# A change to a kernel

A Trainium2 kernel in raw Bass. Each change is traced through the code before it is run; then its result is given, and at the end why.

## The inputs

From the reference program:

~~~python
D_MODEL = 1024
BATCH = 1
SEQ = 512
DEPTH = 1
CHUNK = 64
Q_BLOCK = 128
MEM_LEN = 256
MIX_WIDTH = D_MODEL
FOX_WIDTH = MIX_WIDTH // 2
FOX_HEAD_DIM = 64
FOX_HEADS = FOX_WIDTH // FOX_HEAD_DIM
GLA_WIDTH = MIX_WIDTH - FOX_WIDTH
GLA_HEADS = 4
GLA_VALUE_DIM = GLA_WIDTH // GLA_HEADS
GLA_KEY_DIM = GLA_VALUE_DIM // 2
GLA_KEY_WIDTH = GLA_HEADS * GLA_KEY_DIM
GLA_GATE_RANK = 16
GLA_TAU = 16.0
XATTN_HEADS = 4
XATTN_HEAD_DIM = D_MODEL // XATTN_HEADS
D_FF = 4 * D_MODEL
EPS = 1e-6
IN_SIZES = (FOX_WIDTH, FOX_WIDTH, FOX_WIDTH, FOX_HEADS,
            GLA_KEY_WIDTH, GLA_KEY_WIDTH, GLA_WIDTH, GLA_GATE_RANK, GLA_WIDTH)
IN_WIDTH = sum(IN_SIZES)
HEAD_DIM = 64
DA_HEADS = 8
DA_V_DIM = 2 * HEAD_DIM
NSA_HEADS = 16
NSA_GROUPS = 2
NSA_HPG = NSA_HEADS // NSA_GROUPS
CMP_BLOCK = 32
CMP_STRIDE = 16
CMP_HIDDEN = 256
SLC_BLOCK = 64
SLC_TOPN = 16
WIN = 512
SLC_Q_BLOCK = 64
D_FF_2 = 2816
ROPE_THETA = 10000.0
NEG_INF = -1e30
FORCE_SCORE = 1e9
NSA_GATE_W = 3 * NSA_HEADS
def setup_inputs(seed=0):
    out = dict(first_inputs(seed))
    for name, value in second_inputs(seed + 1).items():
        if name != "x":
            out[name + "_2"] = value
    return out
def setup_inputs(seed=0):
    import zlib
    import numpy as np
    out = dict(_drawn_inputs(seed))
    spreads = {}
    factors = {'norm_mix_g': 2.891,
     'fox_b_f': 3.05,
     'fox_q_norm_g': 8.0,
     'fox_k_norm_g': 8.0,
     'gla_b_gate': 8.0,
     'gla_out_norm_g': 6.88,
     'norm_xattn_g': 8.0,
     'norm_mem_g': 8.0,
     'xattn_q_norm_g': 8.0,
     'xattn_k_norm_g': 8.0,
     'norm_mlp_g': 3.374,
     'ffn1_norm_2': 4.391,
     'mix_norm_2': 3.837,
     'da_head_norm_2': 35.056,
     'cmp_pos_2': 24.956,
     'ffn2_norm_2': 13.514}
    for name, (base, spread) in spreads.items():
        noise = np.random.default_rng([zlib.crc32(name.encode()), seed]).standard_normal(out[name].shape)
        drawn = base * np.exp(spread * noise) if base else spread * noise
        out[name] = __import__('jax').numpy.asarray(drawn.astype(out[name].dtype))
    for name, factor in factors.items():
        out[name] = (out[name] * factor).astype(out[name].dtype)
    return out
~~~

## The kernel

This version passes the check below. Parts that the changes do not touch are left out, as marked.

~~~python
from contextlib import ExitStack
import numpy as np
import concourse.bass as bass
from concourse import mybir
ALU = mybir.AluOpType
ACT = mybir.ActivationFunctionType
F32 = mybir.dt.float32
F32R = mybir.dt.float32r
AX = mybir.AxisListType
PART = 128
T, M, D = 512, 256, 1024
KT = D // PART
PC = 256
QT = T // PART
HALF = 64
D_FF, D_FF2 = 4096, 2816
CMP_L, CMP_S = 32, 16
NCMP = (T - CMP_L) // CMP_S + 1
EPS = 1e-6
NEG = -1e30
BIG = 3e38
LAM_INIT = 0.8 - 0.6
FOX, GLA_KW, GLA_VW = 512, 256, 512
# ... lines 24 to 31 left out
P0, at = {}, 0
# ... lines 33 to 36 left out
    P0[name_] = at
    at += count_
PANELS = at
# ... lines 40 to 46 left out
NROWS = at
CAUSAL_GROUPS = []
# ... lines 49 to 52 left out
NG, NG_XA, NG_NS = len(CAUSAL_GROUPS), 4, 2 + 2 * len(CAUSAL_GROUPS)
CKEY = 32
UINIT = 8
# ... lines 56 to 59 left out
FINIT = 4
# ... lines 61 to 66 left out
NORM = {"mix": 0, "mem": 1, "xattn": 2, "mlp": 3, "ffn1": 4, "mix2": 5, "ffn2": 6, "final": 7}
def constants():
    p = np.arange(PART)
    parts, where, at = [], {}, 0
    def put(name, a):
        nonlocal at
        a = np.asarray(a, np.float32).reshape(PART, -1)
        where[name] = at
        at += a.shape[1]
        parts.append(a)
# ... lines 77 to 87 left out
    put("chunk", np.tile(np.arange(T)[None, :] % HALF != 0, (PART, 1)))
# ... lines 89 to 107 left out
CONSTS, CAT = constants()
N_ROW_LOADS = len(ROWS) + 2
def build(nc, d, out):
    ctx = ExitStack()
    with ctx:
        def sb(name, shape, dt=F32):
            return ctx.enter_context(nc.sbuf_tensor(name, shape, dt))
        def sem(name):
            return ctx.enter_context(nc.semaphore(name))
# ... lines 117 to 122 left out
        wh = sb("wh", [PART, 2, KT, PC], F32R)
        wl = sb("wl", [PART, 2, KT, PC], F32R)
        cst = sb("cst", [PART, CONSTS.shape[1]])
# ... lines 126 to 136 left out
        AW = 16512
        arena = sb("arena", [PART, AW])
        class Arena:
            def __init__(self, at=0):
                self.at = at
            def __call__(self, *shape):
                n = int(np.prod(shape))
                assert self.at + n <= AW, (self.at, n)
                v = arena[:, self.at:self.at + n]
                self.at += n
                if len(shape) == 2:
                    v = v.rearrange("p (a b) -> p a b", a=shape[0])
                elif len(shape) == 3:
                    v = v.rearrange("p (a b c) -> p a b c", a=shape[0], b=shape[1])
                return v
        memT = arena[:, AW - KT * M:].rearrange("p (k t) -> p k t", k=KT)
        def bank(name):
            return ctx.enter_context(nc.psum_tensor(name, [PART, 512], F32))
        pl = [bank("lin0"), bank("lin1")]
        ps = [bank("score0"), bank("score1")]
        pt = [bank("turned0"), bank("turned1")]
        po = [bank("mix0"), bank("mix1")]
        def c_(name, n, rows=PART):
            return cst[0:rows, CAT[name]:CAT[name] + n]
        ident = c_("ident", PART)
        ones = c_("ones", PART)
        eps = c_("eps", 1)
        def gcol(name, k):
            return gT[:, ROWS[name] + k:ROWS[name] + k + 1]
# ... lines 166 to 168 left out
        lin_done = sem("lin_done")
        lin_freed = [sem("lin_freed0"), sem("lin_freed1")]
# ... lines 171 to 185 left out
        cb_f, cb_hi, cb_lo, cb_o, cb_k = (sem("cb_" + n) for n in ("f", "hi", "lo", "o", "k"))
        kd = sem("kd")
        vt_t, vt_c = sem("vt_t"), sem("vt_c")
# ... lines 189 to 192 left out
        A = Arena()
        x_in, mem_in, rows_in, lp_in = A(QT, D), A(M // PART, D), A(PART), A(4, HALF)
        A = Arena()
# ... lines 196 to 199 left out
        A = Arena()
        SM, PB, PTs = A(2, T), A(2, T), A(2, T)
        att_end = A.at
        A = Arena(att_end)
# ... lines 204 to 208 left out
        H_sq, H_std, H_rs = SM, PB, PTs
        assert A.at <= AW - KT * M
        A = Arena()
        G_z, G_e = A(2, T), A(2, T)
        G_b = A(2, T)
        G_dec = A(2, T // HALF)
        G_qk, G_ke, G_v, G_r = A(4, T), A(2, T), A(QT, GLA_VW), A(4, T)
        G_qs, G_ks, G_es, G_vs = A(2, PART), A(2, PART), A(2, PART), A(GLA_VW)
        G_kn, G_at, G_S = A(2, PART), A(2, 2, HALF), A(2, PART)
        G_O = arena[:, 0:QT * GLA_VW].rearrange("p (t n) -> p t n", t=QT)
        assert A.at <= AW - KT * M
        G_lr = [x[0:16, KT - 1, :] for x in (ah, al)]
        A = Arena(att_end)
        C_on, C_q = A(2, QT, M), A(4, T)
        C_Q, C_K = A(KT, T), A(KT, M)
        assert A.at <= AW - KT * M
        C_V = A(2, D)
        C_rs = PTs
        C_sq, C_std = C_on[:, 0].rearrange("p a b -> p (a b)").rearrange("p (a b) -> p a b", a=2), C_q
        A = Arena(N_end)
        E_t, E_u = A(2, T), A(2, T)
        A = Arena(att_end)
        D_on, D_q, D_k = A(2, QT, PART), A(4, T), A(2, T)
        D_raw, D_t = A(4, T), A(2, T)
        D_V, D_g = A(QT, PC), A(2, T)
        A = Arena(att_end)
        S_on, S_qr, S_q = A(2, QT, PART), A(2, T), A(4, T)
        S_mg = A(KT, T)
        S_kd = A(2, 2, T)
        S_v = A(2, QT, PART)
        S_gate = A(QT, 48)
        S_gs = A(QT, 12)
        S_kc, S_vc = A(2, 2 * CKEY), A(2, 4, HALF)
        S_w2k, S_w2v = A(2, PART), A(2, HALF)
        S_h1 = A(2, 2, 2 * NCMP)
        S_gT = A(T)
        S_vT = S_on.rearrange("p a t n -> p a (t n)")
        assert A.at <= AW, A.at
        S_sg = PB
        S_x2 = S_q
        S_bf = SM
        S_kr = PTs
        S_kraw = PB
        B_h, B_l = ([x[:, 2 * a:2 * a + 2, :].rearrange("p a b -> p (a b)")[:, 0:16 * 2 * NCMP].rearrange("p (j g n) -> p j g n", j=16, g=2)
                     for a in range(2)] for x in (ah, al))
        def tiles(w):
            return w.rearrange("(q p) n -> p q n", p=PART)
        w_in, w_in2 = tiles(d["w_in"]), tiles(d["w_in_2"][0])
        w_out, w_out2 = tiles(d["w_out"]), tiles(d["w_out_2"][0])
        xwq, xwkv, xwo = tiles(d["xattn_wq"]), tiles(d["xattn_wkv"]), tiles(d["xattn_wo"])
        mw1, mw2 = tiles(d["mlp_w1"]), tiles(d["mlp_w2"])
        ffw = {n: tuple(tiles(d[f"{n}_{w}_2"][0]) for w in ("w1", "w3", "w2")) for n in ("ffn1", "ffn2")}
        wda, wns = tiles(d["w_proj_da_2"][0]), tiles(d["w_proj_nsa_2"][0])
        cw1 = [tiles(d["cmp_w1_2"][0, a]) for a in range(2)]
        block = ctx.enter_context(nc.Block())
        @block.sync
        def _(sp):
            sp.dma_start(cst[:], d["consts"]).then_inc(ld_const, 16)
            sp.dma_start(x_in, d["x"][0].rearrange("(t p) n -> p t n", p=PART)).then_inc(ld_x, 16)
            n_rows = 0
            for name, r in ROWS.items():
                v = d[name]
                if name in ("fox_q_norm_g", "fox_k_norm_g"):
                    for a in range(2):
                        sp.dma_start(rows_in[r:r + 1, a * HALF:(a + 1) * HALF], v.rearrange("(a n) -> a n", a=1)).then_inc(ld_rows, 16)
                        n_rows += 1
                    continue
                if name == "cmp_pos_2":
                    v = v[0].rearrange("v (j b) e -> (v j) (b e)", b=2)
                elif name == "da_head_norm_2":
                    v = v[0]
                elif len(v.shape) == 2:
                    v = v[0].rearrange("(k p) -> k p", p=PART)
# ... lines 282 to 290 left out
            def load(p, s, src):
                if not (isinstance(p, int) and p < 2):
                    sp.wait_ge(conv_done, p - 1)
                    sp.sem_inc(go_sp, 1)
                sp.dma_start(raw[:, s, 0:src.shape[1], 0:src.shape[2]], src).then_inc(raw_in[s], 16)
            def run(p0, n, w, col, rows=KT):
                if n <= 2:
                    for j in range(n):
                        load(p0 + j, (p0 + j) % 2, w[:, 0:rows, col + j * PC:col + (j + 1) * PC])
                    return
                with sp.Fori(0, n // 2) as i:
                    for j in range(2):
                        load(i * 2 + (p0 + j), (p0 + j) % 2, w[:, 0:rows, bass.ds(i * (2 * PC) + (col + j * PC), PC)])
# ... lines 304 to 343 left out
            def alternate(p0, wa, ca, wb):
                with sp.Fori(0, 4) as i:
                    load(i * 2 + p0, p0 % 2, wa[:, :, bass.ds(i * PC + ca, PC)])
                    load(i * 2 + (p0 + 1), (p0 + 1) % 2, wb[:, :, bass.ds(i * PC, PC)])
# ... lines 348 to 368 left out
        def _(pool):
# ... lines 370 to 372 left out
            def cut(p, s):
                pool.wait_ge(raw_in[s], landed(p, s))
                if not (isinstance(p, int) and p < 2):
                    pool.wait_ge(lin_done, p * 2 - 2)
                nc.gpsimd.tensor_tensor(wh[:, s], raw[:, s], one, ALU.mult).then_inc(hi_done, 1)
                pool.wait_ge(hi_done, p + 1)
                nc.gpsimd.tensor_tensor(wl[:, s], raw[:, s], wh[:, s].bitcast(F32), ALU.subtract).then_inc(conv_done, 1)
            def landed(p, s):
                if isinstance(p, int):
                    return 16 * (p // 2 + 1 + (s == small % 2 and p >= small))
                return p * 8 + (16 + 16 * (s == small % 2) - 8 * s)
# ... lines 384 to 393 left out
        def _(pe):
# ... lines 395 to 398 left out
            pe.sem_inc(gl_i, 2)
            def product(o, w, x, first, last):
                nc.tensor.matmul(o, w[0], x[0], start=first, stop=False)
                nc.tensor.matmul(o, w[0], x[1], start=False, stop=False)
                return nc.tensor.matmul(o, w[1], x[0], start=False, stop=last)
            def begin(p, c):
                if not (isinstance(p, int) and p == 0):
                    pe.wait_ge(lin_freed[c], p)
            def panel_t(p, s, act, n=T, kt=KT, m=PART, each=None, paired=False):
                pe.wait_ge(conv_done, p + 1)
                if paired:
                    begin(p, 0)
                    begin(p, 1)
                    for k in range(kt):
                        each(k)
                        for c in range(2):
                            cols = slice(c * PART, (c + 1) * PART)
                            mm = product(pl[c][:, 0:n], (wh[:, s, k, cols], wl[:, s, k, cols]), (act[0][:, k, 0:n], act[1][:, k, 0:n]), k == 0, k == kt - 1)
                            if k == kt - 1:
                                mm.then_inc(lin_done, 1)
                    return
                for c in range(2):
                    begin(p, c)
                    mc = m if isinstance(m, int) else m[c]
                    for k in range(kt):
# ... lines 424 to 426 left out
                        mm = product(pl[c][0:mc, 0:n], (wh[:, s, k, cols], wl[:, s, k, cols]),
                                     (act[0][:, k, 0:n], act[1][:, k, 0:n]), k == 0, k == kt - 1)
                    mm.then_inc(lin_done, 1)
            def panel_n(p, s, act, cols=(0, PC), tiles_=((0, 1), (2, 3)), only=None, between=None):
                pe.wait_ge(conv_done, p + 1)
                for c in range(2) if only is None else (only,):
# ... lines 433 to 436 left out
                    for j, t in enumerate(tiles_[c]):
                        for k in range(KT):
                            tok = slice(t * PART, (t + 1) * PART)
                            mm = product(pl[c][:, j * n:(j + 1) * n], (act[0][:, k, tok], act[1][:, k, tok]),
                                         (wh[:, s, k, cols[0]:cols[1]], wl[:, s, k, cols[0]:cols[1]]), k == 0, k == KT - 1)
                    mm.then_inc(lin_done, 1)
            X, Y = (xh, xl), (ah, al)
            def normed(call):
                return lambda k: pe.wait_ge(nm_lo, 8 * NORM[call] + k + 1)
            def mean(call, n=T):
                pe.wait_ge(nm_ac, 7 * NORM[call] + 7)
                if NORM[call]:
                    pe.wait_ge(nm_std, NORM[call])
                nc.tensor.matmul(po[0][:, 0:n], ones, N_acc[:, 0:n], start=True, stop=True).then_inc(nm_mm, 1)
            def groups(U, gs):
                n = len(gs)
# ... lines 453 to 475 left out
            def width(g):
                return sum(u["nk"] for u in g)
            def causal_groups(q, k, v, dv):
                gs = []
                for group in CAUSAL_GROUPS:
                    g = []
                    for n, (pr, a, t, col) in enumerate(group):
                        nk = (t + 1) * PART
                        g.append(dict(qk=[(q(pr, a, slice(t * PART, nk)), k(pr, a, nk))], col=col, nk=nk,
                                      pv=[(n * dv, dv, [col + b * PART for b in range(t + 1)], [v(pr, a, b) for b in range(t + 1)])]))
                    gs.append(g)
                return gs
            def turn_back(F, src, at=0):
                f = at % 2
                pe.wait_ge(fin_read, F - 1)
                for t in range(QT):
                    mm = nc.tensor.transpose(pt[f][:, t * PART:(t + 1) * PART], src[:, t, :], ident)
                mm.then_inc(fin_t, 1)
            pe.wait_ge(ld_const, 16)
            pe.wait_ge(ld_rows, 16 * N_ROW_LOADS)
            nc.tensor.transpose(pt[0][:, 0:NROWS], rows_in[0:NROWS, :], cst[0:NROWS, CAT["ident"]:CAT["ident"] + NROWS]).then_inc(st_t, 1)
            pe.wait_ge(ld_x, 16)
            for g in range(1, 17):
# ... lines 499 to 508 left out
            def head_sums(j, tile_sq, lhs):
                if j >= 2:
                    pe.wait_ge(hn_std, j - 1)
                for a, sq in enumerate(tile_sq):
                    mm = nc.tensor.matmul(po[j % 2][:, 0:sq.shape[-1]], lhs, sq, start=(a == 0), stop=(a == len(tile_sq) - 1))
                mm.then_inc(hn_mm, 1)
            def fox_sums(p):
                for c in range(2):
                    pe.wait_ge(lin_freed[c], p + 1)
                    head_sums(2 * (p - P0["fqk"]) + c, [H_sq[:, c, :]], c_("block", PART))
# ... lines 519 to 528 left out
            pe.wait_ge(lam_s, 5)
            nc.tensor.matmul(ps[0][:, 0:1], cst[0:1, CAT["ones"]:CAT["ones"] + PART], lam[0:1, 2:3], start=True, stop=True).then_inc(lam_p, 1)
            pe.wait_ge(lam_d, 1)
            with pe.Fori(0, 2) as i:
# ... lines 533 to 535 left out
                U = i * NG + U0["fox"]
# ... lines 537 to 595 left out
            def pair_sums(p, j, n):
                for c in range(2):
                    pe.wait_ge(lin_freed[c], p + 1)
                head_sums(j, [C_sq[:, c, 0:n] for c in range(2)], ones)
# ... lines 600 to 620 left out
            with pe.Fori(0, 2) as i:
                pe.wait_ge(at_st, i + (A0["xa"] + 1))
                pe.wait_ge(fin_read, i * 4 + F0["xa"])
                U = i * NG_XA + U0["xa"]
# ... lines 625 to 659 left out
            def rotate(o, src):
                nc.tensor.matmul(o[:, :], c_("rot", PART), src, start=True, stop=True).then_inc(rp_t, 1)
            with pe.Fori(0, 2) as r:
                for e in range(2):
# ... lines 664 to 666 left out
                    U = it * NG + U0["da"]
# ... lines 668 to 676 left out
                    def rotate_keys():
                        for c in range(2):
                            pe.wait_ge(lin_freed[c], p + 2)
                            rotate(po[c], D_raw[:, 2 + c, :])
# ... lines 681 to 686 left out
                                            lambda pr, a, b: D_V[:, b, pr * PART:(pr + 1) * PART], PART))
                pe.wait_ge(fin_rs, it + 2)
                for pr in range(2):
                    turn_back(it * 2 + (F0["da"] + pr), D_on[:, pr], pr)
            def alternate(p0, outputs):
                with pe.Fori(0, 4) as i:
                    panel_t(i * 2 + p0, p0 % 2, X)
                    pe.wait_ge(fin_read, outputs)
                    panel_t(i * 2 + (p0 + 1), (p0 + 1) % 2, Y)
            alternate(P0["mda"], F0["ns"])
            p = P0["kv"]
            panel_t(p, p % 2, X)
            for br in range(2):
                panel_t(p + 1 + br, (p + 1 + br) % 2, X)
            q = p + 3
            pe.wait_ge(conv_done, q + 1)
            begin(q, 0)
            for k in range(KT):
                mm = product(pl[0][0:48, :], (wh[:, q % 2, k, 0:48], wl[:, q % 2, k, 0:48]), (xh[:, k, :], xl[:, k, :]), k == 0, k == KT - 1)
            mm.then_inc(lin_done, 2)
            for br in range(2):
                pe.wait_ge(lin_freed[1], p + 2 + br)
                for t in range(QT):
                    mm = nc.tensor.transpose(pt[br][:, t * PART:(t + 1) * PART], S_vT[:, br, t * PART:(t + 1) * PART], ident)
                mm.then_inc(vt_t, 1)
            for br in range(2):
                pe.wait_ge(lin_freed[0], p + 2 + br)
                rotate(po[br], S_kraw[:, br, :])
            pe.wait_ge(lin_freed[0], p + 4)
            for t in range(QT):
                mm = nc.tensor.transpose(ps[0][:, t * 48:(t + 1) * 48], S_gT[0:48, t * PART:(t + 1) * PART], cst[0:48, CAT["ident"]:CAT["ident"] + 48])
            mm.then_inc(vt_t, 1)
            for a in range(2):
                for part in range(2):
                    q = P0["cmp"] + 2 * a + part
                    pe.wait_ge(conv_done, q + 1)
                    for c in range(2):
                        if part == 0:
                            begin(q, c)
                        if part == 0 and c == 0:
                            pe.wait_ge(cb_lo, 2 * a + 2)
                        for k in range(KT):
                            j = part * KT + k
                            cols = slice(c * PART, (c + 1) * PART)
                            mm = product(pl[c][:, 0:2 * NCMP], (wh[:, q % 2, k, cols], wl[:, q % 2, k, cols]),
                                         (B_h[a][:, j].rearrange("p g n -> p (g n)"), B_l[a][:, j].rearrange("p g n -> p (g n)")), j == 0, j == 15)
                        mm.then_inc(lin_done, 1)
            for c in range(2):
                pe.wait_ge(lin_freed[c], P0["cmp"] + 4)
            pe.wait_ge(ld_late, 16 * 6)
            pe.wait_ge(kd, 2)
            for c in range(2):
                mm = nc.tensor.matmul(po[0][:, 0:2 * NCMP], S_w2k[:, c, :], S_h1[:, 0, c, :], start=(c == 0), stop=(c == 1))
            mm.then_inc(cb_o, 1)
            for g in range(2):
                for c in range(2):
                    mm = nc.tensor.matmul(po[1][0:NCMP, g * HALF:(g + 1) * HALF], S_h1[:, 1, c, g * NCMP:(g + 1) * NCMP], S_w2v[:, c, :],
                                          start=(c == 0), stop=(c == 1))
            mm.then_inc(cb_o, 1)
            pe.wait_ge(cb_k, 2)
            with pe.Fori(0, 2) as g:
                kv = bass.ds(g, 1)
                for e in range(2):
                    it = g * 2 + e
                    p = it + P0["nq"]
                    U = it * NG_NS + U0["ns"]
                    panel_t(p, (P0["nq"] + e) % 2, X)
                    if e:
                        pe.wait_ge(at_of, U)
                        for pr in range(2):
                            turn_back(it * 2 + (F0["ns"] - 2 + pr), S_on[:, pr], pr)
                    for c in range(2):
                        pe.wait_ge(lin_freed[c], p + 1)
                        rotate(po[c], S_qr[:, c, :])
                    pe.wait_ge(fin_read, it * 2 + F0["ns"])
                    pe.wait_ge(at_st, it + (A0["ns"] + 1))
                    gs = []
                    for pr in range(2):
                        gs.append([dict(qk=[(S_qr[:, pr, t * PART:(t + 1) * PART], S_kc[:, kv, :].rearrange("p a n -> p (a n)"))], col=t * 2 * CKEY, nk=2 * CKEY,
                                        pv=[(t // 2 * PC, PC, [t // 2 * PART], [S_vc[:, kv].rearrange("p a n d -> p (a n d)")])] if t % 2 else [])
                                   for t in range(QT)])
                    for br in range(2):
                        gs += causal_groups(lambda pr, a, tok: S_q[:, 2 * pr + a, tok], lambda pr, a, nk: S_kd[:, br, kv, 0:nk].rearrange("p a n -> p (a n)"),
                                            lambda pr, a, b: S_v[:, br, b, bass.ds(g * HALF, HALF)], HALF)
                    groups(U, gs)
# ... lines 772 to 788 left out
        def _(act):
# ... lines 790 to 792 left out
            act.sem_inc(ml_hi, 2)
            def tile(p, c):
                act.wait_ge(lin_done, p * 2 + (c + 1))
            def dyn(buf, e):
                return buf[:, bass.ds(e, 1), :].rearrange("p a n -> p (a n)")
            def evac(p, c, dst, func=ACT.Copy, rows=PART, n=T, **kw):
                tile(p, c)
                nc.scalar.activation(dst, pl[c][0:rows, 0:n], func, **kw).then_inc(lin_freed[c], 1)
            def squares(name, src, ready, n=T):
                call = NORM[name]
                for k in range(KT):
                    ready(k)
                    if k >= 2:
                        act.wait_ge(nm_ac, 7 * call + max(k - 2, 1))
                    elif call:
                        act.wait_ge(nm_ac, 7 * call)
                    nc.scalar.activation(N_sq[:, k % 2, 0:n], src[:, k, 0:n], ACT.Square).then_inc(nm_sq, 1)
            def mean(name, n=T):
                act.wait_ge(nm_mm, NORM[name] + 1)
                nc.scalar.activation(N_std[:, 0:n], po[0][:, 0:n], ACT.Sqrt, bias=eps, scale=1.0 / D).then_inc(nm_std, 1)
            def norm_high(name, dst, n=T, after=None, ks=range(KT)):
                if after:
                    act.wait_ge(lin_done, 2 * after)
                for k in ks:
                    act.wait_ge(nm_xn, 8 * NORM[name] + k + 1)
                    nc.scalar.activation(dst[:, k, 0:n], N_xn[:, k % 2, 0:n], ACT.Copy).then_inc(nm_hi, 1)
            def norm(name, ready, dst=xh):
                squares(name, h, ready)
                mean(name)
                if dst is not None:
                    norm_high(name, dst)
            def after(p0):
                return lambda k: act.wait_ge(lin_freed[k % 2], p0 + k // 2 + 1)
            def groups(U, gs):
                n = len(gs)
                for s in range(n + 2):
# ... lines 829 to 844 left out
                    if j >= 0:
# ... lines 846 to 848 left out
                        act.sem_inc(go_act, 1)
                        nc.scalar.activation(PTs[:, j % 2, 0:w], pt[j % 2][:, 0:w], ACT.Copy).then_inc(at_pt, 1)
            def causal_groups(at=0):
                gs = []
                for g in CAUSAL_GROUPS:
                    gs.append(([(t + 1) * PART for _, _, t, _ in g], -1.0, at))
                    at += len(g)
                return gs
            def finish(F, dst, at=0):
                act.wait_ge(fin_t, F + 1)
                act.sem_inc(go_act, 1)
                nc.scalar.activation(dst, pt[at % 2][:, :], ACT.Copy).then_inc(fin_hi, 1)
            act.wait_ge(st_t, 1)
            nc.scalar.activation(gT[:], pt[0][:, 0:NROWS], ACT.Copy).then_inc(st_c, 1)
            for g in range(1, 17):
                if g == 9:
# ... lines 865 to 867 left out
                dst, n = (h[:, g - 1, :], T) if g < 9 else (memT[:, g - 9, :], M)
                nc.scalar.activation(dst, pt[g % 2][:, 0:n], ACT.Copy).then_inc(st_c, 1)
            norm_high("mix", xh)
            act.wait_ge(lam_s, 2)
            nc.scalar.activation(lam[0:1, 0:2], lam[0:1, 0:2], ACT.Exp).then_inc(lam_s, 1)
            def root(j, std, n, width):
                act.wait_ge(hn_mm, j + 1)
                if j >= 2:
                    act.wait_ge(hn_rs, j - 1)
                nc.scalar.activation(std[:, j % 2, 0:n], po[j % 2][:, 0:n], ACT.Sqrt, bias=eps, scale=1.0 / width).then_inc(hn_std, 1)
# ... lines 878 to 880 left out
            tile(p, 1)
            nc.scalar.activation(G_lr[0], pl[1][0:16, :], ACT.Copy).then_inc(gl_hi, 1)
            act.wait_ge(lin_freed[0], p + 1)
            nc.scalar.activation(X_e[0:8, :], X_z[0:8, :], ACT.Abs).then_inc(ls_a, 1)
# ... lines 885 to 888 left out
            for p in range(P0["fqk"], P0["fv"] + 2):
                for c in range(2):
                    tile(p, c)
                    if p < P0["fv"]:
                        k = 2 * (p - P0["fqk"]) + c
                        nc.scalar.activation(X_qk[:, k, :], pl[c][:, :], ACT.Copy)
                        if k >= 2:
                            act.wait_ge(hn_mm, k - 1)
                        nc.scalar.activation(H_sq[:, c, :], pl[c][:, :], ACT.Square).then_inc(lin_freed[c], 1)
                    else:
                        j = p - P0["fv"]
                        nc.scalar.activation(X_v[:, 2 * c:2 * c + 2, j * PC:(j + 1) * PC], pl[c][:, :].rearrange("p (a n) -> p a n", a=2),
                                             ACT.Copy).then_inc(lin_freed[c], 1)
                if P0["fqk"] < p <= P0["fv"]:
                    for c in range(2):
# ... lines 904 to 936 left out
            for j in range(2):
                for c in range(2):
                    p = P0["gv"] + j
                    tile(p, c)
                    nc.scalar.activation(G_v[:, 2 * c:2 * c + 2, j * PC:(j + 1) * PC], pl[c][:, :].rearrange("p (a n) -> p a n", a=2),
                                         ACT.Copy).then_inc(lin_freed[c], 1)
            for j in range(2):
                for c in range(2):
                    evac(P0["gr"] + j, c, G_r[:, 2 * j + c, :], ACT.Silu)
            with act.Fori(0, QT) as i:
                act.wait_ge(gl_i, i * 2 + 2)
                act.sem_inc(go_act, 1)
                nc.scalar.activation(G_vs, dyn(G_v, i), ACT.Copy).then_inc(gl_v, 1)
                act.wait_ge(gl_i, i * 2 + 4)
                act.sem_inc(go_act, 1)
# ... lines 952 to 962 left out
            for hd in range(4):
                act.wait_ge(fin_g, hd + 1)
                nc.scalar.activation(ah[:, 4 + hd, :], G_r[:, hd, :], ACT.Copy).then_inc(fin_hi, 1)
            squares("mem", memT, lambda k: act.wait_ge(fin_read, F0["gla"] + 4), n=M)
            mean("mem", M)
# ... lines 968 to 970 left out
            def evac_pair(p, j, dst, n):
                for c in range(2):
                    tile(p, c)
                    nc.scalar.activation(dst[:, 2 * (j % 4) + c, :], pl[c][:, 0:n], ACT.Copy)
                    if j > 8:
                        act.wait_ge(hn_mm, j)
                    nc.scalar.activation(C_sq[:, c, 0:n], pl[c][:, 0:n], ACT.Square).then_inc(lin_freed[c], 1)
            for j in range(4):
                evac_pair(P0["xk"] + j, 8 + j, C_K, M)
# ... lines 980 to 999 left out
            with act.Fori(0, D_FF // D) as r:
                for j in range(4):
                    for c in range(2):
# ... lines 1003 to 1006 left out
                        act.sem_inc(go_act, 1)
                        nc.scalar.activation(E_t[:, c, :], pl[c][:, :], ACT.Relu).then_inc(lin_freed[c], 1)
                        act.wait_ge(ml_u, m + 1)
                        nc.scalar.activation(ah[:, k, :], E_u[:, c, :], ACT.Copy).then_inc(ml_hi, 1)
            def gated(p, m, j):
                for c in range(2):
                    act.wait_ge(lin_freed[c], p)
                    tile(p, c)
                    act.sem_inc(go_act, 1)
                    nc.scalar.activation(E_t[:, c, :], pl[c][:, :], ACT.Silu).then_inc(lin_freed[c], 1)
                for c in range(2):
                    act.wait_ge(lin_freed[c], p + 2)
                    act.sem_inc(go_act, 1)
                    nc.scalar.activation(ah[:, 2 * j + c, :], E_u[:, c, :], ACT.Copy).then_inc(ml_hi, 1)
            def ffn(name, before):
                norm(name, after(before))
                p0, m0 = P0[name], MLP0[name]
                with act.Fori(0, 2) as r:
                    for j in range(4):
                        gated(r * 12 + (p0 + 2 * j), None, j)
                for j in range(3):
                    gated(p0 + 24 + 2 * j, None, j)
            ffn("ffn1", P0["mlp"] + 28)
            norm("mix2", after(P0["ffn1"] + 30))
            def da_parts(it):
                for pr in range(2):
                    act.wait_ge(fin_g, it * 2 + (4 + pr + 1))
                    act.sem_inc(go_act, 1)
                    nc.scalar.activation(dyn(ah, it * 2 + pr), D_g[:, pr, :], ACT.Copy).then_inc(fin_hi, 1)
            with act.Fori(0, 2) as r:
                for e in range(2):
# ... lines 1038 to 1047 left out
                    for c in range(2):
                        tile(p + 2, c)
                        act.sem_inc(go_act, 1)
                        nc.scalar.activation(D_V[:, 2 * c:2 * c + 2, :], pl[c][:, :].rearrange("p (a n) -> p a n", a=2), ACT.Copy).then_inc(lin_freed[c], 1)
                    groups(it * NG + U0["da"], causal_groups())
                    act.wait_ge(at_of, it * NG + (U0["da"] + NG))
# ... lines 1054 to 1056 left out
                            op = nc.scalar.activation(D_g[:, pr, t * PART:(t + 1) * PART], D_on[:, pr, t, :], ACT.Square,
                                                      accum_out=hss[:, QT * pr + t:QT * pr + t + 1])
                    op.then_inc(fin_ss, 1)
                    act.wait_ge(fin_ss, it + (1 + 1))
                    nc.scalar.activation(hstd[:, 0:8], hss[:, 0:8], ACT.Sqrt, bias=eps, scale=1.0 / PART).then_inc(fin_std, 1)
                da_parts(r * 2 + 1)
            def gates(p0):
                with act.Fori(0, 4) as i:
                    for c in range(2):
                        act.wait_ge(lin_freed[c], i * 2 + p0)
                        tile(i * 2 + p0, c)
                        act.sem_inc(go_act, 1)
                        nc.scalar.activation(S_sg[:, c, :], pl[c][:, :], ACT.Sigmoid).then_inc(lin_freed[c], 1)
            gates(P0["mda"])
            p = P0["kv"]
            for a in range(2):
                tile(p, a)
                for g in range(2):
                    r = slice(g * HALF, (g + 1) * HALF)
                    nc.scalar.activation(S_x2[0:HALF, 2 * a + g, :], pl[a][r, :], ACT.Copy)
                    op = nc.scalar.activation(S_x2[HALF:PART, 2 * a + g, 0:T - 1], pl[a][r, 1:T], ACT.Copy)
                op.then_inc(lin_freed[a], 1)
            for j in range(4):
                act.wait_ge(cb_f, j + 1)
                nc.scalar.activation(B_h[j // 2][:, :, j % 2, :], S_bf[:, j % 2, 0:16 * NCMP].rearrange("p (j n) -> p j n", j=16), ACT.Copy).then_inc(cb_hi, 1)
            for br in range(2):
                evac(p + 1 + br, 0, S_kraw[:, br, :])
                evac(p + 1 + br, 1, S_vT[:, br, :])
            evac(p + 3, 0, S_gT[0:48, :], ACT.Sigmoid, rows=48)
            for br in range(2):
                act.wait_ge(vt_t, br + 1)
                nc.scalar.activation(S_v[:, br].rearrange("p a n -> p (a n)"), pt[br][:, :], ACT.Copy).then_inc(vt_c, 1)
            act.sem_inc(lin_freed[1], 1)
            act.wait_ge(vt_t, 3)
            nc.scalar.activation(S_gate.rearrange("p a n -> p (a n)"), ps[0][:, 0:QT * 48], ACT.Copy).then_inc(vt_c, 1)
            for a in range(2):
                for c in range(2):
                    tile(P0["cmp"] + 2 * a + 1, c)
                    act.sem_inc(lin_freed[c], 1)
                    nc.scalar.activation(S_h1[:, a, c, :], pl[c][:, 0:2 * NCMP], ACT.Gelu_apprx_tanh).then_inc(lin_freed[c], 1)
            act.wait_ge(cb_o, 1)
            act.wait_ge(zero_s, 3)
            for a in range(2):
                half = slice(a * HALF, (a + 1) * HALF)
                op = nc.scalar.activation(S_kc[half, :, a * CKEY:a * CKEY + NCMP], po[0][half, 0:2 * NCMP].rearrange("p (g n) -> p g n", g=2), ACT.Copy)
            op.then_inc(cb_k, 1)
            act.wait_ge(cb_o, 2)
            for n in range(4):
                op = nc.scalar.activation(S_vc[n * CKEY:n * CKEY + NCMP, :, n, :], po[1][0:NCMP, 0:2 * HALF].rearrange("p (g n) -> p g n", g=2), ACT.Copy)
            op.then_inc(cb_k, 1)
            def ns_parts(it):
                for pr in range(2):
                    finish(it * 2 + (F0["ns"] + pr), dyn(ah, it * 2 + pr), pr)
            with act.Fori(0, 2) as g:
                for e in range(2):
                    it = g * 2 + e
                    act.wait_ge(at_s, it * NG_NS + U0["ns"])
                    act.wait_ge(at_st, it + A0["ns"])
                    for c in range(2):
                        evac(it + P0["nq"], c, S_qr[:, c, :])
                    if e:
                        ns_parts(g * 2)
                    groups(it * NG_NS + U0["ns"], [([QT * 2 * CKEY], float(HALF) ** -0.5, None)] * 2 + causal_groups(0) + causal_groups(16))
                ns_parts(g * 2 + 1)
            gates(P0["mnsa"])
            act.wait_ge(lin_done, 2 * P0["wout2"])
            for k in range(KT):
                act.wait_ge(mg_t, 2 + k + 1)
                nc.scalar.activation(ah[:, k, :], S_mg[:, k, :], ACT.Copy).then_inc(mg_hi, 1)
            ffn("ffn2", P0["wout2"])
            norm("final", after(P0["ffn2"] + 30), dst=None)
            for g in range(2 * QT):
                act.wait_ge(out_t, g + 1)
                nc.scalar.activation(O_nat[:, g // 2, (g % 2) * 512:(g % 2 + 1) * 512], pt[g % 2][:, :], ACT.Copy).then_inc(out_c, 1)
        @block.vector
        def _(dve):
# ... lines 1133 to 1141 left out
            def dyn(buf, e):
                return buf[:, bass.ds(e, 1), :].rearrange("p a n -> p (a n)")
            def tile(p, c):
                dve.wait_ge(lin_done, p * 2 + (c + 1))
            def low(dst, full, hi, done):
                nc.vector.tensor_tensor(dst, full, hi.bitcast(F32), ALU.subtract).then_inc(done, 1)
            def accumulate(name, k, n=T):
                call = NORM[name]
                dve.wait_ge(nm_sq, 8 * call + k + 1)
                if k == 1 and call:
                    dve.wait_ge(nm_rs, call)
                if k > 1:
                    dve.wait_ge(nm_ac, 7 * call + k - 1)
                nc.vector.tensor_tensor(N_acc[:, 0:n], N_sq[:, 0, 0:n] if k == 1 else N_acc[:, 0:n], N_sq[:, k % 2, 0:n], ALU.add).then_inc(nm_ac, 1)
# ... lines 1156 to 1169 left out
            def norm_root(name, n):
                dve.wait_ge(nm_std, NORM[name] + 1)
                if NORM[name]:
                    dve.wait_ge(nm_lo, 8 * NORM[name])
                nc.vector.reciprocal(N_rs[:, 0:n], N_std[:, 0:n]).then_inc(nm_rs, 1)
            def norm_low(call, k, n, dst):
                dve.wait_ge(nm_hi, 8 * call + k + 1)
                low(dst[1][:, k, 0:n], N_xn[:, k % 2, 0:n], dst[0][:, k, 0:n], nm_lo)
            def residual(p0, name, scale=1.0):
                for k in range(KT):
                    add(p0 + k // 2, k % 2, h[:, k, :], scale)
                    if name and k >= 2:
                        accumulate(name, k - 1)
                if name:
                    accumulate(name, KT - 1)
            def add(p, c, hk, scale):
                tile(p, c)
                if scale == 1.0:
                    nc.vector.tensor_tensor(hk, pl[c][:, :], hk, ALU.add).then_inc(lin_freed[c], 1)
                else:
                    nc.vector.scalar_tensor_tensor(hk, pl[c][:, :], scale, hk, ALU.mult, ALU.add).then_inc(lin_freed[c], 1)
            def groups(U, gs, out, coefs=None):
                n = len(gs)
                for s in range(n + 3):
# ... lines 1194 to 1208 left out
                    if 0 <= j < n:
                        if "cmp" in gs[j]:
                            dve.wait_ge(cs_s, gs[j]["cmp"] + 1)
                            dve.sem_inc(go_dve, 1)
                        lo, hi = gs[j]["at"]
# ... lines 1214 to 1220 left out
            def score_tiles(tiles_):
                def run(s):
                    for col, nk, mask, scale, at in tiles_:
                        op = nc.vector.tensor_tensor_reduce(out=SM[:, s % 2, col:col + nk], in0=ps[s % 2][:, col:col + nk], in1=mask, scale=scale,
                                                            scalar=BIG, op0=ALU.add, op1=ALU.min, accum_out=negm[:, at:at + 1])
                    op.then_inc(at_m, 1)
                return run
            def causal_groups(at=0):
                gs = []
                for g in CAUSAL_GROUPS:
                    gs.append(dict(scores=score_tiles([(col, (t + 1) * PART, causal[:, T - (t + 1) * PART:], -float(HALF) ** -0.5, at + m)
                                                       for m, (_, _, t, col) in enumerate(g)]), at=(at, at + len(g))))
                    at += len(g)
                return gs
            def finish(F, dst_h, dst_l, at=0):
                dve.wait_ge(fin_hi, F + 1)
                low(dst_l, pt[at % 2][:, :], dst_h, fin_read)
# ... lines 1238 to 1271 left out
            dve.wait_ge(lam_p, 1)
            nc.vector.tensor_copy(lam[:, 3:4], ps[0][:, 0:1]).then_inc(lam_d, 1)
            dve.wait_ge(hn_out, 8)
            with dve.Fori(0, 2) as i:
# ... lines 1276 to 1286 left out
                def out_fox(j):
                    for m, (pr, a, t, _) in enumerate(CAUSAL_GROUPS[j]):
                        at = gs[j]["at"][0] + m
                        op = nc.vector.tensor_scalar(X_on[:, pr, t, a * HALF:(a + 1) * HALF], po[j % 2][:, m * HALF:(m + 1) * HALF], rinv[:, at:at + 1], None, ALU.mult)
                    op.then_inc(at_of, 1)
# ... lines 1292 to 1381 left out
                def out_xa(j):
                    for m in range(2):
                        op = nc.vector.tensor_scalar(C_on[:, j // 2, 2 * (j % 2) + m, :], po[j % 2][:, m * M:(m + 1) * M], rinv[:, 2 * j + m:2 * j + m + 1], None, ALU.mult)
                    op.then_inc(at_of, 1)
# ... lines 1386 to 1390 left out
            def mlp(r):
                for j in range(4):
                    for c in range(2):
                        k = 2 * j + c
                        m = r * 8 + (MLP0["mlp"] + k)
                        dve.wait_ge(lin_freed[c], r * 8 + (P0["mlp"] + j + 1))
                        dve.wait_ge(ml_lo, m - 1)
                        dve.sem_inc(go_dve, 1)
                        nc.vector.tensor_tensor(E_u[:, c, :], E_t[:, c, :], E_t[:, c, :], ALU.mult).then_inc(ml_u, 1)
                        dve.wait_ge(ml_hi, m + 1)
                        low(al[:, k, :], E_u[:, c, :], ah[:, k, :], ml_lo)
# ... lines 1402 to 1406 left out
            def gated(p, m, j):
                for c in range(2):
                    dve.wait_ge(lin_freed[c], p + 1)
                    dve.wait_ge(ml_lo, m)
                    tile(p + 1, c)
                    dve.sem_inc(go_dve, 1)
                    nc.vector.tensor_tensor(E_u[:, c, :], pl[c][:, :], E_t[:, c, :], ALU.mult).then_inc(lin_freed[c], 1)
                for c in range(2):
                    dve.wait_ge(ml_hi, m + (c + 1))
                    low(al[:, 2 * j + c, :], E_u[:, c, :], ah[:, 2 * j + c, :], ml_lo)
            def ffn(name, gain, after):
                norm(name, gain)
                p0, m0 = P0[name], MLP0[name]
                with dve.Fori(0, 2) as r:
                    for j in range(4):
                        gated(r * 12 + (p0 + 2 * j), r * 8 + (m0 + 2 * j), j)
                    residual(r * 12 + (p0 + 8), None, 0.5)
                for j in range(3):
                    gated(p0 + 24 + 2 * j, m0 + 16 + 2 * j, j)
                residual(p0 + 30, after, 0.5)
# ... lines 1427 to 1430 left out
            def da_parts(it):
                for pr in range(2):
                    dve.wait_ge(fin_t, it * 2 + (F0["da"] + pr + 1))
                    dve.sem_inc(go_dve, 1)
                    gain = gT[:, bass.ds(it * 2 + (ROWS["da_head_norm_2"] + pr), 1)]
                    nc.vector.tensor_scalar(D_g[:, pr, :], pt[pr][:, :], gain, 1.0 - LAM_INIT, ALU.mult, ALU.mult).then_inc(fin_g, 1)
                for pr in range(2):
                    dve.wait_ge(fin_hi, it * 2 + (F0["da"] + pr + 1))
                    low(dyn(al, it * 2 + pr), D_g[:, pr, :], dyn(ah, it * 2 + pr), fin_read)
            def da_rope(it, which, src, rot, add):
                for c in range(2):
                    dve.wait_ge(rp_t, it * 4 + (R0["da"] + 2 * which + c + 1))
                    dve.sem_inc(go_dve, 1)
                    nc.vector.tensor_tensor(src[:, c, :], src[:, c, :], cos, ALU.mult)
                    nc.vector.tensor_tensor(D_t[:, c, :], rot[c][:, :], sin, ALU.mult).then_inc(rp_a, 1)
                for c in range(2):
                    dve.wait_ge(rp_a, it * 4 + (RA0["da"] + 2 * which + c + 1))
                    dve.sem_inc(go_dve, 1)
                    op = add(c)
                return op
            dve.wait_ge(zero_s, 1)
            with dve.Fori(0, 2) as r:
                for e in range(2):
# ... lines 1454 to 1456 left out
                    def add_q(c):
                        for a in range(2):
                            half = slice(a * HALF, (a + 1) * HALF)
                            op = nc.vector.tensor_tensor(D_q[half, 2 * c + a, :], D_raw[half, c, :], D_t[half, c, :], ALU.add)
                        return op
                    da_rope(it, 0, D_raw[:, 0:2], ps, add_q).then_inc(rp_b, 1)
                    dve.wait_ge(rp_b, it + 1)
                    da_rope(it, 1, D_raw[:, 2:4], po,
                            lambda c: nc.vector.tensor_tensor(D_k[:, c, :], D_raw[:, 2 + c, :], D_t[:, c, :], ALU.add)).then_inc(at_st, 1)
                    U = it * NG + U0["da"]
                    gs = causal_groups()
                    def coef_da(j):
                        if CAUSAL_GROUPS[j][0][1]:
                            lo, hi = gs[j]["at"]
                            nc.vector.tensor_scalar(coef[:, lo:hi], rinv[:, lo:hi], lam[:, 3:4], None, ALU.mult).then_inc(at_cf, 1)
# ... lines 1472 to 1493 left out
            def merge(p0, adds):
                with dve.Fori(0, 4) as i:
                    for c in range(2):
# ... lines 1497 to 1502 left out
                        dve.sem_inc(go_dve, 1)
                        nc.vector.tensor_tensor(SM[:, c, :] if adds else mg, pl[c][:, :], S_sg[:, c, :], ALU.mult).then_inc(lin_freed[c], 1)
                        if adds:
                            dve.wait_ge(lin_freed[c], p + 1)
# ... lines 1507 to 1548 left out
            def ns_parts(it):
                for pr in range(2):
                    finish(it * 2 + (F0["ns"] + pr), dyn(ah, it * 2 + pr), dyn(al, it * 2 + pr), pr)
            with dve.Fori(0, 2) as g:
                for e in range(2):
# ... lines 1554 to 1556 left out
                    U = it * NG_NS + U0["ns"]
# ... lines 1558 to 1571 left out
                    def cmp_scores(s):
                        w, n = QT * 2 * CKEY, it * 2 + s
                        sm = SM[:, s % 2, 0:w]
                        tiles_ = sm.rearrange("p (u k) -> p u k", k=CKEY)
                        top = negm[:, 32 + 8 * s:40 + 8 * s]
                        nc.vector.tensor_tensor(sm, ps[s % 2][:, 0:w], cmpm, ALU.add).then_inc(cs_a, 1)
                        dve.wait_ge(cs_a, n + 1)
                        dve.sem_inc(go_dve, 1)
                        nc.vector.tensor_reduce(top, tiles_, AX.X, ALU.max).then_inc(cs_m, 1)
                        dve.wait_ge(cs_m, n + 1)
                        dve.sem_inc(go_dve, 1)
                        nc.vector.tensor_tensor(tiles_, tiles_, top.unsqueeze(2).to_broadcast([PART, 2 * QT, CKEY]), ALU.subtract).then_inc(at_m, 1)
                    gs = [dict(scores=cmp_scores, cmp=it * 2 + pr, at=(32 + 8 * pr, 40 + 8 * pr), w=QT * 2 * CKEY) for pr in range(2)]
                    gs += causal_groups(0) + causal_groups(16)
                    def coef_ns(j):
                        lo, hi = gs[j]["at"]
                        if j < 2:
                            gate = S_gs[:, :, 6 * j:6 * j + 6:3]
                            op = nc.vector.tensor_tensor(coef[:, lo:hi].rearrange("p (t a) -> p t a", a=2), rinv[:, lo:hi].rearrange("p (t a) -> p t a", a=2), gate, ALU.mult)
                        else:
                            br = 1 + (j - 2) // NG
                            for m, (pr, a, t, _) in enumerate(CAUSAL_GROUPS[(j - 2) % NG]):
                                col = 6 * pr + 3 * a + br
                                op = nc.vector.tensor_tensor(coef[:, lo + m:lo + m + 1], rinv[:, lo + m:lo + m + 1], S_gs[:, t, col:col + 1], ALU.mult)
                        op.then_inc(at_cf, 1)
# ... lines 1597 to 1620 left out
_INS = ["x", "mem", "norm_mix_g", "w_in", "fox_b_f", "fox_q_norm_g", "fox_k_norm_g", "gla_w_gate2", "gla_b_gate", "gla_out_norm_g", "w_out",
# ... lines 1622 to 1624 left out
def kernel(**inputs):
# ... lines 1626 to 1629 left out
    for name in _INS + ["consts"]:
        a = CONSTS if name == "consts" else np.ascontiguousarray(inputs[name])
        arrays[f"in_{name}_dram"] = a
        d[name] = nc.dram_tensor(f"in_{name}_dram", a.shape, mybir.dt.from_np(a.dtype), kind="ExternalInput").ap()
    out = nc.dram_tensor("out_0_dram", (1, T, D), F32, kind="ExternalOutput").ap()
# ... lines 1635 to 1638 left out
~~~

## The check

Each version is built for the chip and then run in the instruction-level simulator with its race detector on. The run must end, and the outputs must be finite and agree with the reference within bounds. A version can fail by a data race, a semaphore race, a deadlock, NaN or inf, wrong values, a read of memory that it has not written, or a refusal by the build. The simulator fills memory that was never written with NaN and refuses most reads of bytes that still belong to an earlier tile.

## Change 1, to the kernel above

~~~diff
--- before.py
+++ after.py
@@ -242,6 +242,7 @@
         S_w2k, S_w2v = A(2, PART), A(2, HALF)
         S_h1 = A(2, 2, 2 * NCMP)
         S_gT = A(T)
+        S_hT = S_gT.rearrange("p (a n) -> p a n", a=2)
         S_vT = S_on.rearrange("p a t n -> p a (t n)")
         assert A.at <= AW, A.at
         S_sg = PB
@@ -720,19 +721,21 @@
                 for part in range(2):
                     q = P0["cmp"] + 2 * a + part
                     pe.wait_ge(conv_done, q + 1)
-                    for c in range(2):
-                        if part == 0:
-                            begin(q, c)
-                        if part == 0 and c == 0:
-                            pe.wait_ge(cb_lo, 2 * a + 2)
-                        for k in range(KT):
-                            j = part * KT + k
-                            cols = slice(c * PART, (c + 1) * PART)
-                            mm = product(pl[c][:, 0:2 * NCMP], (wh[:, q % 2, k, cols], wl[:, q % 2, k, cols]),
-                                         (B_h[a][:, j].rearrange("p g n -> p (g n)"), B_l[a][:, j].rearrange("p g n -> p (g n)")), j == 0, j == 15)
-                        mm.then_inc(lin_done, 1)
-            for c in range(2):
-                pe.wait_ge(lin_freed[c], P0["cmp"] + 4)
+                    if part == 0:
+                        begin(q, 0)
+                        pe.wait_ge(cb_lo, 2 * a + 2)
+                    for k in range(KT):
+                        j = part * KT + k
+                        mm = product(pl[0][0:2 * NCMP, 0:PC], tuple(x[a][:, j].rearrange("p g n -> p (g n)") for x in (B_h, B_l)),
+                                     (wh[:, q % 2, k, :], wl[:, q % 2, k, :]), j == 0, j == 15)
+                    mm.then_inc(lin_done, 2)
+            for a in range(2):
+                pe.wait_ge(lin_freed[0], P0["cmp"] + 2 * a + 2)
+                for c in range(2):
+                    mm = nc.tensor.transpose(ps[1][:, (2 * a + c) * 2 * NCMP:(2 * a + c + 1) * 2 * NCMP], S_hT[0:2 * NCMP, a, c * PART:(c + 1) * PART],
+                                             cst[0:2 * NCMP, CAT["ident"]:CAT["ident"] + 2 * NCMP])
+            mm.then_inc(vt_t, 1)
+            pe.wait_ge(vt_c, 3 + 1)
             pe.wait_ge(ld_late, 16 * 6)
             pe.wait_ge(kd, 2)
             for c in range(2):
@@ -1090,10 +1093,11 @@
             act.wait_ge(vt_t, 3)
             nc.scalar.activation(S_gate.rearrange("p a n -> p (a n)"), ps[0][:, 0:QT * 48], ACT.Copy).then_inc(vt_c, 1)
             for a in range(2):
-                for c in range(2):
-                    tile(P0["cmp"] + 2 * a + 1, c)
-                    act.sem_inc(lin_freed[c], 1)
-                    nc.scalar.activation(S_h1[:, a, c, :], pl[c][:, 0:2 * NCMP], ACT.Gelu_apprx_tanh).then_inc(lin_freed[c], 1)
+                act.wait_ge(lin_done, 2 * (P0["cmp"] + 2 * a + 2))
+                nc.scalar.activation(S_hT[0:2 * NCMP, a, :], pl[0][0:2 * NCMP, 0:PC], ACT.Gelu_apprx_tanh).then_inc(lin_freed[0], 2)
+                act.sem_inc(lin_freed[1], 2)
+            act.wait_ge(vt_t, 3 + 1)
+            nc.scalar.activation(S_h1.rearrange("p a c n -> p (a c n)"), ps[1][:, 0:8 * NCMP], ACT.Copy).then_inc(vt_c, 1)
             act.wait_ge(cb_o, 1)
             act.wait_ge(zero_s, 3)
             for a in range(2):
~~~

### Trace

1. The hunks, in diff order.
   - Arena: adds `S_hT`, a [128, 2, 256] view of `S_gT` (512 floats). Nothing is allocated.
   - PE: the compression product is turned round. `B_h`/`B_l` become stationary and `wh`/`wl` moving, the output is `pl[0][0:62, 0:256]`, and `lin_done` rises by 2 per panel. `pl[1]`, `begin(q, 1)` and the two closing `lin_freed` waits go. Four transposes of `S_hT` into `ps[1]` are added, with a fourth `vt_t` increment and a wait for `vt_c` 4.
   - ACT: Gelu goes from `pl[0]` to `S_hT`, `lin_freed[0]` rises by 2 on it and `lin_freed[1]` by 2 from the sequencer. Then `vt_t` 4 is awaited, `ps[1]` is copied to `S_h1`, and `vt_c` is incremented.

2. Shapes of the product. NCMP = (512-32)//16+1 = 31, so 2*NCMP = 62. `B_h[a]` is [128, 16, 2, 31]; `[:, j]` flattens to [128, 62], contiguous. Moving `wh[:, q % 2, k, :]` is [128, 256]. The output is 62 partitions by 256 fp32 = 1024 bytes, within one 2 KiB bank. Both sides are F32R in SBUF, and `lhsT.T @ rhs` gives token by hidden, contracting the same 128 rows as before. `product` receives w = (B_h, B_l) and x = (wh, wl), forming hi·hi, hi·lo and lo·hi. That is the same set of three terms as before with the middle two exchanged.

3. Accumulation. At part 0, k 0, j is 0 and `start` is set on the first of the three matmuls only. At part 0, k 7, j is 7; part 1, k 0 has j 8 with no start; j 15 carries stop. Does another group start in `pl[0]` between parts? For one `a`, PE issues nothing between parts but `pe.wait_ge(conv_done, q + 1)`. By the Trainium skill's PSUM page, a start clears the bits over the bank and the written quadrants, here 0 and 1, which hold only this group. Rows 62 and 63 are never read.

4. `lin_done`. Each panel formerly gave 1+1 and now gives 2 on its last matmul. With C = `P0["cmp"]`, after panels C, C+1, C+2, C+3 the values are 2C+2, 2C+4, 2C+6, 2C+8. ACT waits `2 * (P0["cmp"] + 2 * a + 2)`: 2C+4 for a=0 and 2C+8 for a=1, exactly the second part of each. Pool's `pool.wait_ge(lin_done, p * 2 - 2)` at p = C+2 wants 2C+2, the end of panel C, the last reader of that slot. The Trainium skill says matmuls complete in program order, so an increment on the last one covers the panel.

5. `lin_freed[0]`. The gate evacuation is panel kv+3, and PE's earlier `pe.wait_ge(lin_freed[0], p + 4)` shows it stands at kv+4 then. The panel list is partly left out, but the old closing wait at C+4 with two increments per `a` needs C at this point, so C = kv+4. `begin(C, 0)` is met. Gelu a=0 raises it to C+2, which `begin(C+2, 0)` wants before the second product overwrites `pl[0]`. Gelu a=1 raises it to C+4. Could the second product overlap Gelu's read of the first in the same bank? The increment is attached to the activation, so it fires on completion. No collision.

6. `lin_freed[1]`. ACT gives kv+3 at `evac(p + 2, 1, ...)`, then `act.sem_inc(lin_freed[1], 1)` to C, then 2 and 2 to C+4. A sequencer increment does not by itself prove earlier engine work complete. Is anything on `pl[1]` guarded only by it? The last read of `pl[1]` is the `S_vT` evacuation for br=1, and PE itself waited `lin_freed[1], p + 2 + br` = kv+3 before transposing that slice, a count the sequencer increment cannot supply: ACT reaches it only after `vt_t` 2. Compression no longer touches `pl[1]`. The next PE write there is the nq panel, whose `begin` wants C+4, the sum of every increment so far, so no later one can stand in.

7. `S_hT` over `S_gT`. Who still reads `S_gT`? PE's four gate transposes, ending in the third `vt_t`. ACT does `act.wait_ge(vt_t, 3)` before the `S_gate` copy and hence before either Gelu, so overwriting is safe. `S_hT[0:62, a, :]` is written over all 62 rows and 256 columns; the transposes read `[0:62, a, c*128:(c+1)*128]`, the same bytes. Rows 48 to 61, never written as `S_gT`, are thus written by Gelu first.

8. Is the read of `S_hT` ordered? PE waits `lin_freed[0]` at C+2 for a=0 and C+4 for a=1, each given by that Gelu's completion. Closed.

9. Transposes. Input is [62, 128], identity [62, 62] from `cst`, output [128, 62], all fp32. Column starts are 0, 62, 124, 186, ending at 248 of 512. Each output is fp32, so the paired-slot warning for narrow transposes on the PSUM page does not apply. A start clears bits but not data, so earlier slices keep their values.

10. Is `ps[1]` free? Its last users are the differential-attention rotation and scores. PE's later turn-backs and `wait_ge(fin_read, outputs)` in `alternate` follow outputs derived from those scores, although the lines inside `groups` are partly left out. Between there and here the printed PE code writes `pl`, `pt`, `po` and `ps[0]` only. ACT reads `ps[1]` after `vt_t` 4; PE then waits `vt_c` 4 before going on, so the next score write to `ps[1]` cannot overlap the copy.

11. Layout of `S_h1`. It is `A(2, 2, 62)`, flattened to 248 = 8*31, and column (2a+c)*62+n matches the transposes. Key use `S_h1[:, 0, c, :]` and value use `S_h1[:, 1, c, g*31:(g+1)*31]` find hidden c*128+p on partition p. Both come after `pe.wait_ge(vt_c, 3 + 1)`. `vt_c` counts 1 and 2 for `S_v`, 3 for `S_gate`, 4 here, all on completing ACT instructions. An existing wait for a count up to 3 is still met by the same copies.

12. Cycle check. ACT's a=0 Gelu needs panels C and C+1; PE's a=1 needs that Gelu; ACT's a=1 needs C+2 and C+3; PE then transposes, ACT copies, PE proceeds to `cb_o`, ACT continues. PE does not wait on `vt_c` 4 before supplying `vt_t` 4. `cb_lo` is still awaited at 2 and 4 before B is read. No cycle.

13. Removed waits. `begin(q, 1)` and the `lin_freed[1]` wait at C+4 guarded only `pl[1]` and the c=1 half of `S_h1`; `vt_c` 4 now covers `S_h1`. The `po` writes keep `pe.wait_ge(kd, 2)`. DVE lines 1507 to 1548 are left out, but the end counts of both `lin_freed` semaphores are unchanged.

14. Weighing. The riskiest new access is Gelu's write into the `S_gT` bytes, closed by `act.wait_ge(vt_t, 3)`; next is the read of `S_h1`, closed by `vt_c` 4. Shapes, banks, counts and values agree throughout, so the forecast is a pass, with residual risk in unseen DVE waits.

Verdict before the run: it passes the check (chance of passing: 90 in 100).

### Result

The version passed the check.

## Why change 1 passed

A near version failed with a data race:

~~~text
PsumBankConflict: PSUM bank conflict (core 0): PE WRITE(score1) and the earlier Activation READ(score1) both use PSUM bank 3, partitions 0-31, and nothing orders them: the earlier instruction is Activation instruction #662 and engine PE is only synchronized with Activation instructions through #661.
Prior Instruction I-10763 : ACT Activation wait:S[vt_t]>=4 out=[dt.float32@arena_set+15600:[[16512, 128], [1, 124]]] in=[dt.float32@score1_set:[[512, 128], [1, 124]], 0, 1, 0] func=ActivationFunctionType.Copy  update:S[vt_c]++1
[cut]
~~~

From that version to this one:

~~~diff
--- before.py
+++ after.py
@@ -735,6 +735,6 @@
                     mm = nc.tensor.transpose(ps[1][:, (2 * a + c) * 2 * NCMP:(2 * a + c + 1) * 2 * NCMP], S_hT[0:2 * NCMP, a, c * PART:(c + 1) * PART],
                                              cst[0:2 * NCMP, CAT["ident"]:CAT["ident"] + 2 * NCMP])
-                mm.then_inc(vt_t, 1)
-            pe.wait_ge(vt_c, 3 + 2)
+            mm.then_inc(vt_t, 1)
+            pe.wait_ge(vt_c, 3 + 1)
             pe.wait_ge(ld_late, 16 * 6)
             pe.wait_ge(kd, 2)
@@ -1097,7 +1097,6 @@
                 nc.scalar.activation(S_hT[0:2 * NCMP, a, :], pl[0][0:2 * NCMP, 0:PC], ACT.Gelu_apprx_tanh).then_inc(lin_freed[0], 2)
                 act.sem_inc(lin_freed[1], 2)
-            for a in range(2):
-                act.wait_ge(vt_t, 3 + a + 1)
-                nc.scalar.activation(S_h1[:, a].rearrange("p c n -> p (c n)"), ps[1][:, 4 * a * NCMP:4 * (a + 1) * NCMP], ACT.Copy).then_inc(vt_c, 1)
+            act.wait_ge(vt_t, 3 + 1)
+            nc.scalar.activation(S_h1.rearrange("p a c n -> p (a c n)"), ps[1][:, 0:8 * NCMP], ACT.Copy).then_inc(vt_c, 1)
             act.wait_ge(cb_o, 1)
             act.wait_ge(zero_s, 3)
~~~

The easiest place to break is bank `ps[1]`: PE fills it with four transposes, ACT empties it, and PE later uses it for scores. PE waits for each Gelu separately, so the a=1 transposes may come well after the a=0 ones. Here `mm.then_inc(vt_t, 1)` stands after the loop, on the last transpose. ACT's `act.wait_ge(vt_t, 3 + 1)` therefore holds the single copy of 248 columns until all four writes are done, and `pe.wait_ge(vt_c, 3 + 1)` holds PE until the copy is done.

The near version incremented `vt_t` after each `a`. Its ACT copy of columns 0 to 123, with `vt_t` at 4, could run while PE wrote columns 124 to 247. PE's only wait there was on `lin_freed[0]`, likely met by the a=1 Gelu, just before the copy; the message says PE is synchronized through #661 and the copy is #662. It names only "PE WRITE(score1)"; the a=1 transpose is the likely writer, since after the loop PE waited for `vt_c` 5.

The deciding rule is in the Trainium skill's PSUM page and the message: two engines must be ordered per bank and 32-partition quadrant, and disjoint columns do not help. The kernel before the change did not pass the compression result through `ps[1]`.

On a chip. No chip run of this version is shown, and a pass in the simulator leaves that open.

The trace in hindsight. The forecast was right. Steps 10 and 12 decided it: ACT reads `ps[1]` after `vt_t` 4 and PE waits for `vt_c` 4. Neither set the a=1 transposes against the copy or said that the increment is on the last of the four, and step 14 ranked the `S_gT` bytes first. Step 2 is false in "with the middle two exchanged": of the three products, the second and third change places. Step 2 took the F32R type of `ah`/`al` from a left-out declaration, step 5 took C = kv+4 from the waits, and step 10 leaned on `groups`, partly left out. The pass settles, for the simulator, the doubt about unseen DVE waits.

To carry over. When one engine fills a PSUM bank in several pieces that another engine copies out, check that the copy waits for the last write to the bank, or that each later write waits for the copy; disjoint columns give no protection.
